# A change to a kernel

A Trainium2 kernel in raw Bass. Each change is traced through the code before it is run; then its result is given, and at the end why.

## The inputs

From the reference program:

~~~python
D_MODEL = 1024
BATCH = 1
SEQ = 1024
DEPTH = 2
DEC_BATCH = 8
DEC_SEQ = 4
PAST_LEN = 4096
PAGE_SIZE = 128
N_A_LAYERS = DEPTH // 2
N_B_LAYERS = DEPTH - N_A_LAYERS
D_CONV = D_MODEL
CONV_A_WIDTH = 31
HEAD_DIM = 64
N_HEADS = D_MODEL // HEAD_DIM
D_FF = ((8 * D_MODEL // 3 + 127) // 128) * 128
FFN_CONV_WIDTH = 3
Q_BLOCK = 128
SB_BIAS_INIT = -6.0
EPS = 1e-6
kernel_name = "yoco_conformer_stickbreaking_step"
_drawn_inputs = setup_inputs
def setup_inputs(seed: int = 0) -> dict:
    key = jax.random.key(seed)
    ks = iter(jax.random.split(key, 40))
    f32 = jnp.float32
    n_pages = PAST_LEN // PAGE_SIZE
    n_used = DEC_BATCH * n_pages
    n_pool = n_used + max(n_used // 4, 1)
    hd = N_HEADS * HEAD_DIM
    def nrm(shape, scale):
        return jax.random.normal(next(ks), shape, f32) * scale
    def gain(shape):
        return 1.0 + nrm(shape, 0.02)
    x_prompt = nrm((BATCH, SEQ, D_MODEL), 1.0)
    x_sample = nrm((DEC_BATCH, DEC_SEQ, D_MODEL), 1.0)
    state_conv_a = nrm((N_A_LAYERS, DEC_BATCH, CONV_A_WIDTH - 1, D_CONV), 0.5)
    state_ffn_conv = nrm((DEPTH, DEC_BATCH, FFN_CONV_WIDTH - 1, D_FF), 1.0)
    cache_k = nrm((n_pool, PAGE_SIZE, N_HEADS, HEAD_DIM), 1.0)
    cache_v = nrm((n_pool, PAGE_SIZE, N_HEADS, HEAD_DIM), 1.0)
    perm = jax.random.permutation(next(ks), n_pool)
    page_table = perm[:n_used].reshape(DEC_BATCH, n_pages).astype(jnp.int32)
    return {
        'x_prompt': x_prompt,
        'x_sample': x_sample,
        'state_conv_a': state_conv_a,
        'state_ffn_conv': state_ffn_conv,
        'cache_k': cache_k,
        'cache_v': cache_v,
        'page_table': page_table,
        'norm_mix_pre': gain((DEPTH, D_MODEL)),
        'norm_mix_post': gain((DEPTH, D_MODEL)),
        'norm_ffn_pre': gain((DEPTH, D_MODEL)),
        'norm_ffn_post': gain((DEPTH, D_MODEL)),
        'conv_w_glu': nrm((N_A_LAYERS, D_MODEL, 2 * D_CONV), D_MODEL ** -0.5),
        'conv_b_glu': nrm((N_A_LAYERS, 2 * D_CONV), 0.02),
        'conv_w_dw': nrm((N_A_LAYERS, CONV_A_WIDTH, D_CONV), CONV_A_WIDTH ** -0.5),
        'conv_b_dw': nrm((N_A_LAYERS, D_CONV), 0.02),
        'conv_ln_g': gain((N_A_LAYERS, D_CONV)),
        'conv_ln_b': nrm((N_A_LAYERS, D_CONV), 0.02),
        'conv_w_out': nrm((N_A_LAYERS, D_CONV, D_MODEL), D_CONV ** -0.5),
        'conv_b_out': nrm((N_A_LAYERS, D_MODEL), 0.02),
        'kv_norm': gain((D_MODEL,)),
        'w_k': nrm((D_MODEL, hd), D_MODEL ** -0.5),
        'w_v': nrm((D_MODEL, hd), D_MODEL ** -0.5),
        'w_q': nrm((N_B_LAYERS, D_MODEL, hd), D_MODEL ** -0.5),
        'w_o': nrm((N_B_LAYERS, hd, D_MODEL), hd ** -0.5),
        'sb_bias': SB_BIAS_INIT + nrm((N_B_LAYERS, N_HEADS), 0.1),
        'ffn_w_gate': nrm((DEPTH, D_MODEL, D_FF), D_MODEL ** -0.5),
        'ffn_w_up': nrm((DEPTH, D_MODEL, D_FF), D_MODEL ** -0.5),
        'ffn_w_dw': nrm((DEPTH, FFN_CONV_WIDTH, D_FF), FFN_CONV_WIDTH ** -0.5),
        'ffn_w_down': nrm((DEPTH, D_FF, D_MODEL), D_FF ** -0.5),
    }
def setup_inputs(seed=0):
    import zlib
    import numpy as np
    out = dict(_drawn_inputs(seed))
    spreads = {}
    factors = {'norm_ffn_post': 3.723, 'kv_norm': 2.83}
    for name, (base, spread) in spreads.items():
        noise = np.random.default_rng([zlib.crc32(name.encode()), seed]).standard_normal(out[name].shape)
        drawn = base * np.exp(spread * noise) if base else spread * noise
        out[name] = __import__('jax').numpy.asarray(drawn.astype(out[name].dtype))
    for name, factor in factors.items():
        out[name] = (out[name] * factor).astype(out[name].dtype)
    return out
~~~

## The kernel

This version passes the check below. Parts that the changes do not touch are left out, as marked.

~~~python
from contextlib import ExitStack
import concourse.bass as bass
from concourse import mybir
F32 = mybir.dt.float32
F32R = mybir.dt.float32r
I32 = mybir.dt.int32
ALU = mybir.AluOpType
ACT = mybir.ActivationFunctionType
ds = bass.ds
P = 128
D = 1024
KB = D // P
NP = 1024
DB, DQ = 8, 4
NS = DB * DQ
T = NP + NS
# ... lines 17 to 19 left out
CW = 31
ST = CW - 1
HEADS, HD = 16, 64
PAIRS = HEADS // 2
# ... lines 24 to 26 left out
NH = T // 2
HP1 = NP - NH
CH = [(0, 352), (352, 352), (704, 352)]
CW2 = NH // 2
(V_MIX_PRE, V_MIX_POST, V_FFN_PRE, V_FFN_POST, V_BGLU, V_BDW, V_LNG, V_LNB, V_BOUT, V_KV, V_DW) = (
    0, 2, 4, 6, 8, 10, 11, 12, 13, 14, 15)
NV = V_DW + CW
RING = 2
PE_TAPS = (10, 10, 10, 10, 10, 10, 10, 16)
EV = 16
KR, VR = 6, 6
V_EARLY, V_LAG = 4, 8
CP = 4
def yoco_step(nc, ins, outs):
# ... lines 41 to 47 left out
    ROW = 4 * T
    H_AT, AR_AT = base, base + KB * ROW
    WT_AT = AR_AT + 30 * ROW
    TB_AT = WT_AT + 6 * 4096
# ... lines 52 to 63 left out
    xh = at("xh", [P, KB, T], F32R, AR_AT)
    xl = at("xl", [P, KB, T], F32R, AR_AT + 8 * ROW)
    mT = at("mT", [P, KB, T], F32, AR_AT + 16 * ROW)
# ... lines 67 to 70 left out
    WIN = ST + NP + 2
    UW = WIN + DB * (ST + DQ)
    UP = (UW + 7) // 8 * 8
# ... lines 74 to 80 left out
    def bench(name, n, shape=(P, NH)):
        return at(name, list(shape), F32, TB_AT + n * SL)
    xl32 = at("xl32", [P, KB, T], F32, AR_AT + 8 * ROW)
# ... lines 84 to 86 left out
    moA, moB = slots("moA", [P, KB, NH], F32, 48), slots("moB", [P, KB, NH], F32, 32)
# ... lines 88 to 98 left out
    m_out = [bench(f"m_out{j}", j) for j in range(2)]
    kbuf = [bench(f"kbuf{j}", j) for j in range(2)]
# ... lines 101 to 106 stand in the diff
    RW, RSW, QSW = 1032, 1032, DB * PAIRS * 32
    spot = [AR_AT]
# ... lines 109 to 150 left out
    wt = [at(f"wt{hh}", [P, 512], F32, TB_AT + hh * 2048) for hh in range(2)]
# ... lines 152 to 155 left out
    sq = [at(f"sq{k}", [P, T], F32, AR_AT + (8 + k) * ROW) for k in range(KB)]
    raw = [at(f"raw{j}", [P, KB, P], F32, WT_AT + j * 4096) for j in range(RING)]
    whi = [at(f"whi{j}", [P, KB, P], F32R, WT_AT + 8192 + j * 4096) for j in range(RING)]
    wlo = [at(f"wlo{j}", [P, KB, P], F32R, WT_AT + 16384 + j * 4096) for j in range(RING)]
    tmp = [at(f"tmp{j}", [P, T], F32, TB_AT + j * ROW) for j in range(2)]
    acc = at("acc", [P, T], F32, TB_AT + 2 * ROW)
    sig = at("sig", [P, T], F32, TB_AT)
# ... lines 163 to 166 left out
    spread = at("spread", [P, T], F32, TB_AT + 2 * ROW)
# ... lines 168 to 175 left out
    ident = tiny("ident", [P, P])
    mean1 = tiny("mean1", [P, P])
# ... lines 178 to 182 left out
    sqo = [slots(f"sqo{j}", [P, NH], F32, 56 + j) for j in range(2)]
    std = tiny("std", [P, 10])
    eps = tiny("eps", [P, 1])
    eps_k = tiny("eps_k", [P, 1])
    ssum = tiny("ssum", [P, TT + 1])
    vec = tiny("vec", [P, KB, NV])
# ... lines 189 to 194 left out
    with ExitStack() as ctx:
        PS = ctx.enter_context(nc.psum_tensor("PS", [P, 8, 512], F32))
        def sem(name):
            return ctx.enter_context(nc.semaphore(name))
# ... lines 199 to 206 left out
        w_hi, w_lo, w_used = sem("weights_hi_made"), sem("weights_lo_made"), sem("weights_used")
        ps_a = sem("psum_read_act")
        n_sq, n_mean, n_rt, n_rs = (sem(f"norm_{x}") for x in ("squares", "mean", "root", "scale"))
        m_sq, m_add, h_sq, h_add = (sem(x) for x in ("output_squares", "output_square_sums", "residual_squares", "residual_square_sums"))
        l_mc, f_g = sem("ln_mean_copied"), sem("ffn_gate_scaled")
        c_mean, c_rt, c_rs = sem("square_mean"), sem("root_of_mean"), sem("inverse_root")
        n_t, n_hi, n_lo = sem("scaled"), sem("scaled_hi"), sem("scaled_lo")
        p_t, p_h = sem("post_scaled"), sem("residual_added")
        tr_pe, tr_v = sem("transposed"), sem("transposes_read_dve")
        g_sig, g_ev, g_u, g_win, g_dg, g_tap, g_cin, g_cv, g_tr, g_tre, g_dve, g_out, g_of, g_ut = (sem(f"glu_{x}") for x in (
# ... lines 217 to 223 stand in the diff
        k_tr, k_te = sem("proj_transposed"), sem("proj_transposes_read")
        k_st = [sem(f"proj_stored{j}") for j in range(2)]
        k_tst = [sem(f"proj_token_stored{j}") for j in range(2)]
        a_ld = [sem(f"att_loaded{j}") for j in range(2)]
        a_z, a_sg, a_r, a_w, a_bm, a_pv, a_nb, a_one, a_mk = (sem(f"att_{x}") for x in (
            "scores", "gates", "remainders", "weights", "gate_masked", "outputs",
            "negated_bias", "ones", "mask_made"))
        t_full, t_read = sem("weights_in_turn_bank"), sem("turn_bank_read")
        h_kept, h_back = sem("residual_stored"), sem("residual_back")
        s_in, s_q, s_n, s_nv, s_na, s_np, s_nw, s_nt, s_wn, s_bias, s_tab = (sem(f"smp_{x}") for x in (
# ... lines 234 to 244 left out
        block = ctx.enter_context(nc.Block())
# ... lines 246 to 250 left out
        first, uses, at_t, released, done_by = {}, {}, 0, [], {"act": 0, "dve": 0, "gate": 0}
# ... lines 252 to 265 left out
        SIDE = ([("mean", c) for c in range(5)] + [("tail", j) for j in range(3)] + [("mean", 5), ("mean", 6)]
                + [("turn", i) for i in range(10)] + [("mean", 7)] + [("turn", i) for i in range(10, 20)] + [("rows", 1)]
# ... lines 268 to 274 stand in the diff
            sp.dma_start(raw[b][:, 0:nb, :], src).then_inc(w_raw[b], 16)
        def cols(w, n, k0=0, nb=KB):
            return w[k0 * P:(k0 + nb) * P, ds(n * P, P)].rearrange("(k p) n -> p k n", p=P)
        def split_hi(act, t, turn, b):
            act.wait_ge(w_raw[b], 16 * (turn + 1))
            act.wait_ge(w_used, t + 1)
            nc.scalar.copy(whi[b][:], raw[b][:]).then_inc(w_hi, 1)
        def split_lo(dve, t, b):
            dve.wait_ge(w_hi, t + 1)
            nc.vector.tensor_tensor(wlo[b][:], raw[b][:], whi[b][:].bitcast(F32), ALU.subtract).then_inc(w_lo, 1)
        def product(pe, t, b, s, nb, k0, hi, lo, chunks, start, stop, split=None):
# ... lines 286 to 404 left out
        def glu_pe(pe):
            def gate_or_value(m, b):
                if m >= 1:
                    pe.wait_ge((g_sig, g_ev)[b], m)
# ... lines 409 to 415 stand in the diff
                    a = EV - PE_TAPS[m] + j
                    mm = nc.tensor.matmul(PS[:, 6, :], diag(m, j), pair_sums(m)[:, a:a + 512], start=j == 0, stop=j == PE_TAPS[m] - 1)
                mm.then_inc(g_tap, 1)
            def states(m):
                pe.wait_ge(g_ut, m + 1)
                if m >= 1:
                    pe.wait_ge(g_tre, m)
# ... lines 423 to 429 left out
            def state_rows(r):
# ... lines 431 to 433 left out
                for k in range(4 * r, 4 * r + 4):
                    for j in range(2):
                        c0 = (k % 2) * 240 + j * 120
# ... lines 437 to 442 left out
            for m in range(KB):
                if m + 1 < KB:
                    gate_or_value(m + 1, 0)
# ... lines 446 to 457 stand in the diff
            return u[m % 2][:, WIN:UW].rearrange("p (b w) -> p b w", b=DB)
        def diag(m, j):
            if m % 2 == 0:
                return diag0[:, j, :]
            if j >= 14:
                return diag0[:, j - 14, :]
            return diag1[:, j, :] if j < 6 else diag2[:, j - 6, :]
        def second(m, n0, n1):
            return mT[:, KB - 1, n0:n1] if m < KB - 1 else u[(m + 1) % 2][:, n0:n1]
        def pair_sums(m):
            return second(m, 520, 520 + 527)
        def glu_act(act):
# ... lines 470 to 473 left out
            def diagonals(m, j0=0, j1=14):
                if m >= 2:
                    act.wait_ge(g_tap, m - 1 if j0 == 0 else m)
                for j in range(j0, min(j1, PE_TAPS[m])):
                    a = EV - PE_TAPS[m] + j
                    ins_ = nc.scalar.activation(diag(m, j), ident[:], ACT.Copy, scale=wz[:, m, a:a + 1])
                ins_.then_inc(g_dg, 1)
            def gate(m):
# ... lines 482 to 484 left out
                for c, (c0, w) in enumerate(CH):
                    ins_ = nc.scalar.activation(sig[:, c0:c0 + w], ps(0, c, w), ACT.Sigmoid, bias=vec[:, m, V_BGLU + 1:V_BGLU + 2])
                ins_.then_inc(g_sig, 1)
            def value(m):
# ... lines 489 to 491 left out
                for c, (c0, w) in enumerate(CH):
                    ins_ = nc.scalar.activation(val[:, c0:c0 + w], ps(1, c, w), ACT.Identity, bias=vec[:, m, V_BGLU:V_BGLU + 1])
# ... lines 494 to 502 left out
            def first_taps(m):
                us = u[m % 2]
                if m < KB - 1:
                    act.wait_ge(g_sd, m + 1)
                    nc.scalar.activation(mT[:, m, NP:T], mT[:, m, NP:T], ACT.Identity, bias=vec[:, m, V_BDW:V_BDW + 1])
                else:
                    act.wait_ge(g_u, m + 1)
                    act.wait_ge(g_cv, m)
                    act.wait_ge(g_tap, m)
                nc.scalar.activation(second(m, 0, 513), us[:, 0:1025:2], ACT.Copy, scale=vec[:, m, V_DW:V_DW + 1]).then_inc(g_fa, 1)
# ... lines 513 to 520 stand in the diff
                if m >= 1:
                    act.wait_ge(g_of, m)
                nc.scalar.copy(ustg[0:ST, 0, :], PS[0:ST, 7, 0:P])
                nc.scalar.copy(ustg[:, 1:3, :], PS[0:120, 7, P:3 * P].rearrange("p (j n) -> p j n", j=2)).then_inc(g_tre, 1)
            def state_rows_out(r):
                act.wait_ge(st_pe, r + 1)
                for j in range(2):
                    k = 4 * r + 2 * j
                    ins_ = nc.scalar.copy(stA[:, k:k + 2, :], PS[:, 6 + j, 0:480].rearrange("p (k v) -> p k v", k=2))
# ... lines 530 to 542 left out
            for m in range(KB):
# ... lines 544 to 546 left out
                    gate(m + 1)
                    split_hi(act, 2 * m + 4, m + 2, 0)
# ... lines 549 to 555 stand in the diff
                    diagonals(KB - 1, 14, 16)
                if m + 1 < KB:
# ... lines 558 to 562 left out
        def glu_pool(pool):
            for m in range(KB):
                pool.wait_ge(g_tre, m + 1)
                pool.dma_start(oc_p[0, 0][:, m * P:(m + 1) * P], ustg[0:ST, 0, :]).then_inc(g_out, 16)
                for j in range(2):
                    pool.dma_start(oc_s[0].rearrange("b s d -> (b s) d")[120 * j:120 * j + 120, m * P:(m + 1) * P],
                                   ustg[:, j + 1, :]).then_inc(g_out, 16)
# ... lines 570 to 596 stand in the diff
                dve.wait_ge(g_sig, m + 1)
                dve.wait_ge(g_ev, m + 1)
                if m >= 2:
                    dve.wait_ge(g_tap, m - 1)
                    dve.wait_ge(g_ut, m - 1)
                nc.vector.tensor_tensor(us[:, ST:ST + NP], val[:, 0:NP], sig[:, 0:NP], ALU.mult)
                nc.vector.tensor_tensor(windows(m)[:, :, ST:ST + DQ], val[:, NP:T].rearrange("p (b q) -> p b q", b=DB),
# ... lines 604 to 610 stand in the diff
                if m == KB - 1:
# ... lines 612 to 620 stand in the diff
                for a in range(EV):
                    paired = a - (EV - 1 - n)
                    if a == 1:
                        dve.wait_ge(g_fa, 2 * m + 1)
# ... lines 625 to 634 left out
                    if 0 <= paired < n:
                        if paired == 0:
                            dve.wait_ge(g_cin, m + 1)
                            dve.wait_ge(g_z, m + 1)
                        else:
                            own(2)
                        tap_into(both, pair_sums(m)[:, paired:paired + 512], wz[:, m, paired:paired + 1])
# ... lines 642 to 684 stand in the diff
                c = slice(half * NH, half * NH + NH)
# ... lines 686 to 706 stand in the diff
                dve.wait_ge(l_mc, 1)
            for k in range(KB):
                block = two(mT[:, k, cols_])
                mean = PS[:, 0:2, 0:CW2] if half == 0 else two(mean_h1[:])
                nc.vector.tensor_tensor(block, block, mean, ALU.subtract).then_inc(l_xc, 1)
# ... lines 712 to 740 stand in the diff
        def ln_act(act, half, k0, k1):
            cols_ = slice(half * NH, half * NH + NH)
            for k in range(k0, k1):
                act.wait_ge(l_t, KB * half + k + 1)
                nc.scalar.activation(xl32[:, k, cols_], mT[:, k, cols_], ACT.Silu, bias=vec[:, k, V_LNB:V_LNB + 1],
                                     scale=vec[:, k, V_LNG:V_LNG + 1]).then_inc(n_t, 1)
                act.wait_ge(n_t, KB * (1 + half) + k + 1)
                nc.scalar.copy(xh[:, k, cols_], xl32[:, k, cols_]).then_inc(n_hi, 1)
# ... lines 749 to 758 left out
        def two(ap):
            return ap.rearrange("p (c w) -> p c w", c=2)
# ... lines 761 to 812 left out
        def square_m(act, r, k, src, dst, bias=0.0):
            if k >= 2:
                act.wait_ge(m_add, 7 * r + max(1, k - 2))
            nc.scalar.activation(dst, src, ACT.Square, bias=bias).then_inc(m_sq, 1)
# ... lines 817 to 822 left out
        def square_h(act, w, k, half, ring, post=None):
# ... lines 824 to 834 left out
        def post(dve, p, k, src, gain, rs_, half):
            nc.vector.scalar_tensor_tensor(out=src, in0=src, scalar=vec[:, k, gain:gain + 1], in1=rs_[:],
                                           op0=ALU.mult, op1=ALU.mult).then_inc(p_t, 1)
            dve.wait_ge(p_t, KB * p + k + 1)
            h = hT[:, k, half * NH:half * NH + NH]
            nc.vector.tensor_tensor(h, h, src, ALU.add).then_inc(p_h, 1)
# ... lines 841 to 853 left out
        def x_plain_low(dve, a, k, half, gain, hi, lo):
            dve.wait_ge(n_hi, KB * a + k + 1)
            nc.vector.scalar_tensor_tensor(out=lo[:, k, :], in0=hT[:, k, half * NH:half * NH + NH], scalar=vec[:, k, gain:gain + 1],
                                           in1=hi[:, k, :].bitcast(F32), op0=ALU.mult, op1=ALU.subtract).then_inc(n_lo, 1)
        def x_blocks(dve, a, k0, k1, half, gain, rs_, hi, lo, lo32):
            for k in range(k0, k1):
                x_scaled(dve, k, half, gain, rs_, lo32)
                if k > k0:
                    x_low(dve, a, k - 1, hi, lo, lo32)
            x_low(dve, a, k1 - 1, hi, lo, lo32)
        def out_sp(sp, layer, half, n0=0):
            w = A["conv_w_out"][0] if layer == 0 else A["w_o"][0]
# ... lines 866 to 893 stand in the diff
                ins_ = nc.scalar.copy(dst, out2(use))
            ins_.then_inc(ps_a, 1)
        def out_act0(act, layer):
            if layer == 1:
                for k in range(KB):
                    nc.scalar.copy(xh[:, k, 0:NH], aT[:, k, 0:NH]).then_inc(n_hi, 1)
            for n in range(KB):
                if layer == 1 and n <= 1:
                    for k in range(4 * n, 4 * n + 4):
                        nc.scalar.copy(xh[:, k, NH:T], aT[:, k, NH:T]).then_inc(n_hi, 1)
# ... lines 904 to 918 stand in the diff
                    c = slice(half * NH, half * NH + NH)
                    dve.wait_ge(n_hi, KB * (X_OUT[1] + half) + k + 1)
                    nc.vector.tensor_tensor(xl[:, k, c], aT[:, k, c], xh[:, k, c].bitcast(F32), ALU.subtract).then_inc(n_lo, 1)
            if layer == 1:
                attention_low(0, 0, KB)
# ... lines 924 to 937 stand in the diff
        LOWS_IN = ((), (), (), (), (0, 1), (), (2, 3, 4), (5, 6, 7))
        def out_act1(act, layer):
            p, w, a = 4 * layer, 4 * layer, X_FFN[layer]
            def block(k):
                square_h(act, w, k, 0, sqh, p)
                x_plain_high(act, a, k, 0, p, V_FFN_PRE + layer, xfh)
            table("sqrt_and_others")
            for n in range(KB):
                t = first[f"out{layer}1"] + n
                act.wait_ge(w_used, t + 3)
                next_hi(act, t)
                out_evac(act, layer, 1, n)
                if n == 0:
                    root(act, "m", p, rs_m)
                for k in BLOCKS_IN[n]:
                    block(k)
            root(act, "h", w, rs_x)
        def out_dve1(dve, layer):
# ... lines 956 to 962 stand in the diff
                t = first[f"out{layer}1"] + n
                next_lo(dve, t)
                if n == 1:
                    inverse(dve, "m", p, rs_m)
                    read_by_act(dve, uses[f"out{layer}0"] + KB - 1)
# ... lines 968 to 983 left out
        def ffn_rows_pe(pe, layer, src, bank=6):
# ... lines 985 to 1002 left out
        def up_pe(pe, layer, half):
            t0, u0 = first[f"up{layer}{half}"], uses[f"up{layer}{half}"]
# ... lines 1005 to 1012 left out
        def up_act(act, layer, half):
            t0, u0 = first[f"up{layer}{half}"], uses[f"up{layer}{half}"]
# ... lines 1015 to 1019 left out
            for f in range(FB):
# ... lines 1021 to 1024 left out
                if half == 1:
                    act.wait_ge(f_cv, F - 1)
                    nc.scalar.copy(two(g[:, 2:2 + HP1]), out2(use, HP1 // 2))
                    nc.scalar.copy(g[:, 2 + HP1:GW].rearrange("p (b w) -> p b w", b=DB)[:, :, 2:6],
                                   PS[:, 2 * (use % 3) + 1, HP1 // 2:HP1 // 2 + NS].rearrange("p (b q) -> p b q", b=DB)).then_inc(ps_a, 1)
                if half == 1 and f == 0:
                    root(act, "m", p, acc0)
                    table("gelu_apprx_tanh_and_others")
# ... lines 1033 to 1039 stand in the diff
                    table("gelu_apprx_tanh_and_others")
                act.wait_ge(f_cv, F + 1)
                if F >= 1:
                    act.wait_ge(f_p, F)
# ... lines 1044 to 1050 stand in the diff
            t0, u0 = first[f"up{layer}{half}"], uses[f"up{layer}{half}"]
            p = 4 * layer + 1 + half
            def then(ins_):
                conv_steps[0] += 1
                ins_.then_inc(f_v, 1)
            def own(n=0):
                dve.wait_ge(f_v, conv_steps[0] - n)
# ... lines 1058 to 1066 left out
            for f in range(FB):
# ... lines 1068 to 1109 left out
                if half == 0 and 1 <= f <= 4:
                    add_m(dve, p, 2 * f - 2, acc0, sqo)
                    add_m(dve, p, 2 * f - 1, acc0, sqo)
                if half == 0 and f == 7:
                    inverse(dve, "m", p, acc0)
                if half == 1 and f == 1:
                    inverse(dve, "m", p, acc0)
# ... lines 1117 to 1123 stand in the diff
                dve.wait_ge(f_gel, F + 1)
                if half == 0:
                    then(nc.vector.tensor_tensor(gel[:], gel[:], rs_x[:], ALU.mult))
                    own()
                dve.wait_ge(w_used, t + 4)
                nc.vector.tensor_tensor(two(p_full(f)), two(gel[:]), out2(u0 + 2 * f + 1), ALU.mult).then_inc(f_p, 1)
# ... lines 1130 to 1142 left out
        def down_pe(pe, layer, half):
            t0, u0 = first[f"down{layer}{half}"], uses[f"down{layer}{half}"]
# ... lines 1145 to 1311 left out
        def evac_turned(act, i, use, scale=1.0):
# ... lines 1313 to 1427 left out
            def then(ins_):
                step[0] += 1
                ins_.then_inc(s_nv, 1)
            def own():
                dve.wait_ge(s_nv, step[0])
# ... lines 1433 to 1940 left out
        Y_ROWS = ([(ytok[t], t * P, P) for t in range(4)] + [(ytok[t], NH + t * P, P) for t in range(4)]
# ... lines 1942 to 2061 left out
        @block.tensor
        def _(pe):
# ... lines 2064 to 2072 stand in the diff
                up_pe(pe, 0, half)
                down_pe(pe, 0, half)
# ... lines 2075 to 2086 left out
        @block.scalar
        def _(act):
# ... lines 2089 to 2097 stand in the diff
            out_act1(act, 0)
            for half in range(2):
# ... lines 2100 to 2114 left out
        @block.vector
        def _(dve):
# ... lines 2117 to 2124 stand in the diff
            for half in range(2):
                up_dve(dve, 0, half)
# ... lines 2127 to 2183 left out
~~~

## The check

Each version is built for the chip and then run in the instruction-level simulator with its race detector on. The run must end, and the outputs must be finite and agree with the reference within bounds. A version can fail by a data race, a semaphore race, a deadlock, NaN or inf, wrong values, a read of memory that it has not written, or a refusal by the build. The simulator fills memory that was never written with NaN and refuses most reads of bytes that still belong to an earlier tile.

## Change 1, to the kernel above

~~~diff
--- before.py
+++ after.py
@@ -101,6 +101,7 @@
     sqm = [bench(f"sqm{j}", 2 + j) for j in range(2)]
     sqh = [bench(f"sqh{j}", 4 + j) for j in range(2)]
     mean_h1 = bench("mean_h1", 0)
+    scale_ln = [bench("scale_ln0", 2), bench("scale_ln1", 5)]
     rs_m, acc0, acc1 = bench("rs_m", 0), bench("acc0", 6), bench("acc1", 7)
     tok = [at(f"tok{j}", [P, 5, P], F32, TB_AT + 2 * SL + j * 2560) for j in range(2)]
     aT = at("aT", [P, KB, T], F32, H_AT)
@@ -217,7 +218,7 @@
             "sigmoid", "value_copied", "u", "window_states", "diagonals", "tap_sums", "tap_sums_copied", "conv", "state_transposed",
             "state_read", "vector_step", "state_stored", "state_buffer_free", "state_gathered"))
         g_z, g_wz, g_fa, g_sd = (sem(f"glu_{x}") for x in ("neighbours_added", "paired_taps", "first_taps", "samples_summed"))
-        l_m, l_xc, l_t, l_dg, l_rs, l_z, l_sq = (sem(f"ln_{x}") for x in ("mean", "centred", "scaled", "diagonal", "scale_spread", "sums_cleared", "squares_paired"))
+        l_m, l_xc, l_t, l_sq = (sem(f"ln_{x}") for x in ("mean", "centred", "scaled", "squares_paired"))
         f_cv, f_gel, f_p, f_hi, f_lo, f_v, f_st, f_ft = (sem(f"ffn_{x}") for x in (
             "conv", "gelu", "product", "product_hi", "product_lo", "vector_step", "rows_transposed", "rows_read"))
         m_st, m_ld = ([sem(f"ffn_output_{x}{j}") for j in range(2)] for x in ("stored", "back"))
@@ -268,7 +269,7 @@
                 + [("turn", i) for i in range(20, 32)] + [("mean", c) for c in range(8, 13)]
                 + [("tail", j) for j in range(3, 6)] + [("y", t) for t in range(10)])
         X_OUT, X_FFN, X_KV, X_Q = (1, 9), (3, 11), 5, 7
-        LN_Q, LN_SQ = 0, 0
+        glu_steps = [0]
         conv_steps = [0]
         def load_tile(sp, t, b, src, nb):
             sp.wait_ge(w_lo, t + 1)
@@ -409,7 +410,7 @@
                 product(pe, 2 * m + b, b, b, KB, 0, xh, xl, CH, True, True, 0)
             def taps(m):
                 pe.wait_ge(g_z, m + 1)
-                pe.wait_ge(g_dg, m + 1 if m < KB - 1 else KB + 1)
+                pe.wait_ge(g_dg, m + 1)
                 if m >= 1:
                     pe.wait_ge(g_cin, m)
                 for j in range(PE_TAPS[m]):
@@ -446,12 +447,71 @@
                 if m == 0:
                     pe.wait_ge(st_a, 2)
                     ffn_rows_pe(pe, 0, frow0, 7)
-                if m == KB - 1:
-                    ln_pe_mean(pe, 0, KB - 2)
-                taps(m)
-                if m + 1 < KB:
+                if m < KB - 1:
+                    taps(m)
                     gate_or_value(m + 1, 1)
+                else:
+                    ln_pe_mean(pe, 0, 0, KB - 2)
                 states(m)
+        LAST = ((0, 265), (265, 513)), ((0, 264), (264, 512))
+        def last_taps_pe(pe, h, j0, j1):
+            m, (n0, n1) = KB - 1, LAST[1][h]
+            if h == 0:
+                pe.wait_ge(g_z, KB)
+                pe.wait_ge(g_dg, KB + 1)
+                pe.wait_ge(g_cin, KB - 1)
+            for j in range(j0, j1):
+                mm = nc.tensor.matmul(PS[:, 6 - h, 0:n1 - n0], diag(m, j), pair_sums(m)[:, j + n0:j + n1], start=j == 0, stop=j == EV - 1)
+            if j1 == EV:
+                mm.then_inc(g_tap, 1)
+        def last_taps_out(act, h):
+            n0, n1 = LAST[1][h]
+            act.wait_ge(g_tap, KB + h)
+            if h == 0:
+                act.wait_ge(g_cv, KB - 1)
+            nc.scalar.activation(mT[:, KB - 1, 2 * n0 + 1:2 * n1:2], PS[:, 6 - h, 0:n1 - n0], ACT.Identity,
+                                 bias=vec[:, KB - 1, V_BDW:V_BDW + 1]).then_inc(g_cin, 1)
+        def glu_then(ins_):
+            glu_steps[0] += 1
+            ins_.then_inc(g_dve, 1)
+        def last_taps(dve, h, t0, t1):
+            m, (e0, e1), (o0, o1) = KB - 1, LAST[0][h], LAST[1][h]
+            for t in range(t0, t1):
+                if h == 0 and t <= 3:
+                    dve.wait_ge(g_fa, 2 * m + t - 1)
+                if t >= 4:
+                    dve.wait_ge(g_dve, glu_steps[0] - 1)
+                if t % 2 == 0:
+                    d, src = second(m, e0, e1), u[m % 2][:, t + 2 * e0:t + 2 * e1 - 1:2]
+                else:
+                    d, src = mT[:, m, 2 * o0:2 * o1:2], u[m % 2][:, t + 2 * o0:t + 2 * o1 - 1:2]
+                glu_then(nc.vector.scalar_tensor_tensor(out=d, in0=src, scalar=vec[:, m, V_DW + t:V_DW + t + 1], in1=d,
+                                                        op0=ALU.mult, op1=ALU.add))
+        def last_close(dve, h):
+            m, (o0, o1) = KB - 1, LAST[1][h]
+            odd, both = mT[:, m, 2 * o0:2 * o1:2], mT[:, m, 2 * o0 + 1:2 * o1:2]
+            dve.wait_ge(g_dve, glu_steps[0])
+            dve.wait_ge(g_cin, KB + h)
+            glu_then(nc.vector.tensor_tensor(both, both, second(m, o0 + 1, o1 + 1), ALU.subtract))
+            dve.wait_ge(g_dve, glu_steps[0])
+            glu_then(nc.vector.tensor_tensor(both, both, odd, ALU.subtract))
+            nc.vector.scalar_tensor_tensor(out=odd, in0=odd, scalar=vec[:, m, V_BDW:V_BDW + 1], in1=second(m, o0, o1),
+                                           op0=ALU.add, op1=ALU.add).then_inc(g_cv, 1)
+        def samples(dve, m, prods):
+            win = bass.AP(u[m % 2], WIN, [(UP, P), (ST + DQ, DB), (1, DQ), (1, CW)])
+            wv = bass.AP(vec, m * NV + V_DW, [(KB * NV, P), (0, DB), (0, DQ), (1, CW)])
+            dve.wait_ge(g_win, m + 1)
+            dve.wait_ge(g_u, m + 1)
+            glu_then(nc.vector.tensor_tensor(prods.rearrange("p (b q w) -> p b q w", b=DB, q=DQ), win, wv, ALU.mult))
+            dve.wait_ge(g_dve, glu_steps[0])
+            smp = mT[:, m, NP:T]
+            red = nc.vector.tensor_reduce(smp, prods.rearrange("p (s w) -> p s w", w=CW), mybir.AxisListType.X, ALU.add)
+            if m < KB - 1:
+                red.then_inc(g_sd, 1)
+            else:
+                glu_then(red)
+                dve.wait_ge(g_dve, glu_steps[0])
+                nc.vector.tensor_scalar(smp, smp, vec[:, m, V_BDW:V_BDW + 1], None, ALU.add).then_inc(g_sd, 1)
         def table(name):
             nc.scalar.preload_act_table_set(name)
         def windows(m):
@@ -513,8 +573,6 @@
                 nc.scalar.activation(mT[:, m, 0:NP:2], us[:, 1:1024:2], ACT.Copy, scale=vec[:, m, V_DW + 1:V_DW + 2]).then_inc(g_fa, 1)
             def taps_out(m):
                 act.wait_ge(g_tap, m + 1)
-                if m == KB - 1:
-                    act.wait_ge(g_cv, m)
                 nc.scalar.activation(mT[:, m, 1:NP:2], PS[:, 6, :], ACT.Identity, bias=vec[:, m, V_BDW:V_BDW + 1]).then_inc(g_cin, 1)
             def states_out(m):
                 act.wait_ge(g_tr, m + 1)
@@ -549,7 +607,8 @@
                 if m == 0:
                     act.wait_ge(f_st, 1)
                     nc.scalar.copy(fT[:, :, :], PS[:, 7, 0:19 * FB].rearrange("p (f r) -> p f r", f=FB)).then_inc(f_ft, 1)
-                taps_out(m)
+                if m < KB - 1:
+                    taps_out(m)
                 if m + 2 < KB:
                     diagonals(m + 2)
                 if m == KB - 2:
@@ -570,27 +629,8 @@
                 pool.wait_ge(g_out, 48 * (m + 1))
                 pool.sem_inc(g_of, 1)
         def glu_dve(dve):
-            steps = [0]
-            def then(ins_):
-                steps[0] += 1
-                ins_.then_inc(g_dve, 1)
             def own(n=0):
-                dve.wait_ge(g_dve, steps[0] - n)
-            def samples(m, prods):
-                win = bass.AP(u[m % 2], WIN, [(UP, P), (ST + DQ, DB), (1, DQ), (1, CW)])
-                wv = bass.AP(vec, m * NV + V_DW, [(KB * NV, P), (0, DB), (0, DQ), (1, CW)])
-                dve.wait_ge(g_win, m + 1)
-                dve.wait_ge(g_u, m + 1)
-                then(nc.vector.tensor_tensor(prods.rearrange("p (b q w) -> p b q w", b=DB, q=DQ), win, wv, ALU.mult))
-                own()
-                smp = mT[:, m, NP:T]
-                red = nc.vector.tensor_reduce(smp, prods.rearrange("p (s w) -> p s w", w=CW), mybir.AxisListType.X, ALU.add)
-                if m < KB - 1:
-                    red.then_inc(g_sd, 1)
-                else:
-                    then(red)
-                    own()
-                    nc.vector.tensor_scalar(smp, smp, vec[:, m, V_BDW:V_BDW + 1], None, ALU.add).then_inc(g_sd, 1)
+                dve.wait_ge(g_dve, glu_steps[0] - n)
             split_lo(dve, 2, 0)
             for m in range(KB):
                 us = u[m % 2]
@@ -604,7 +644,7 @@
                                         sig[:, NP:T].rearrange("p (b q) -> p b q", b=DB), ALU.mult).then_inc(g_u, 1)
                 if m < KB - 1:
                     split_lo(dve, 2 * m + 3, 1)
-                    samples(m, second(m, 0, NS * CW))
+                    samples(dve, m, second(m, 0, NS * CW))
                 dve.wait_ge(g_u, m + 1)
                 if m < KB - 1:
                     dve.wait_ge(g_sd, m + 1)
@@ -612,9 +652,11 @@
                     dve.wait_ge(g_tap, m)
                     dve.wait_ge(g_ut, m)
                 nc.vector.tensor_tensor(pair_sums(m), us[:, 1:1055:2], us[:, 2:1056:2], ALU.add).then_inc(g_z, 1)
+                if m == KB - 1:
+                    break
                 even, odd, both = second(m, 0, 513), mT[:, m, 0:NP:2], mT[:, m, 1:NP:2]
                 def tap_into(d, src, w):
-                    then(nc.vector.scalar_tensor_tensor(out=d, in0=src, scalar=w, in1=d, op0=ALU.mult, op1=ALU.add))
+                    glu_then(nc.vector.scalar_tensor_tensor(out=d, in0=src, scalar=w, in1=d, op0=ALU.mult, op1=ALU.add))
                 def weight(tap):
                     return vec[:, m, V_DW + tap:V_DW + tap + 1]
                 n = EV - PE_TAPS[m]
@@ -642,43 +684,41 @@
                     if a == 5 and 2 * m + 4 < first["out00"] + 2:
                         split_lo(dve, 2 * m + 4, 0)
                 own()
-                if n == 0:
-                    dve.wait_ge(g_cin, m + 1)
-                then(nc.vector.tensor_tensor(both, both, even[:, 1:513], ALU.subtract))
+                glu_then(nc.vector.tensor_tensor(both, both, even[:, 1:513], ALU.subtract))
                 own()
-                then(nc.vector.tensor_tensor(both, both, odd, ALU.subtract))
+                glu_then(nc.vector.tensor_tensor(both, both, odd, ALU.subtract))
                 nc.vector.scalar_tensor_tensor(out=odd, in0=odd, scalar=vec[:, m, V_BDW:V_BDW + 1], in1=even[:, 0:512],
                                                op0=ALU.add, op1=ALU.add).then_inc(g_cv, 1)
-            samples(KB - 1, sig[:, 0:NS * CW])
         PARTS = ((0, P), (P, P), (2 * P, P), (3 * P, P), (4 * P, NH - 4 * P))
-        def ln_pe_mean(pe, k0, k1, halves=(0, 1)):
+        def ln_pe_mean(pe, half, k0, k1):
+            bank = (0, 6)[half]
             for k in range(k0, k1):
-                if k == 0:
+                if k == 0 and half == 0:
                     pe.wait_ge(g_sig, KB)
+                if k == 0 and half == 1:
+                    pe.wait_ge(g_cin, KB)
+                    pe.wait_ge(g_tre, KB)
+                pe.wait_ge(g_cv, k + 1 if k < KB - 1 else KB + half)
+                if k == KB - 1 and half == 1:
+                    pe.wait_ge(g_sd, KB)
+                for c in range(2):
+                    mm = nc.tensor.matmul(PS[:, bank + c, 0:CW2], mean1[:], mT[:, k, half * NH + CW2 * c:half * NH + CW2 * c + CW2],
+                                          start=k == 0, stop=k == KB - 1)
+                if k == KB - 1:
+                    mm.then_inc(l_m, 1)
+        def ln_pe_squares(pe, half, k0, k1):
+            bank = (2, 6)[half]
+            for k in range(k0, k1, 2):
+                if k == 0 and half == 0:
                     pe.wait_ge(g_ev, KB)
-                pe.wait_ge(g_cv, k + 1)
-                for c in range(4):
-                    if k == KB - 1 and c == 2:
-                        pe.wait_ge(g_sd, k + 1)
-                    mm = nc.tensor.matmul(PS[:, c, 0:CW2], mean1[:], mT[:, k, CW2 * c:CW2 * c + CW2], start=k == 0, stop=k == KB - 1)
-                    if k == KB - 1 and c % 2 == 1:
-                        mm.then_inc(l_m, 1)
-        def ln_pe_sums(pe, half):
-            pe.wait_ge(l_z, 1 + half)
-            for k in range(0, KB, 2):
+                if k == 0 and half == 1:
+                    pe.wait_ge(l_mc, 1)
                 pe.wait_ge(l_sq, 4 * half + k // 2 + 1)
-                for j, (c0, w) in enumerate(PARTS):
-                    mm = nc.tensor.matmul(PS[0:w, 4 + 2 * half, j:j + 1], sq[k][:, half * NH + c0:half * NH + c0 + w], mean1[:, 0:1],
-                                          start=k == 0 and j == 0, stop=k == KB - 2 and j == 4, skip_group_check=True)
-            mm.then_inc(n_mean, 1)
-        def ln_pe_spread(pe, half):
-            pe.wait_ge(l_dg, 1 + half)
-            if half == 1:
-                pe.wait_ge(g_tre, KB)
-            for c in range(2):
-                mm = nc.tensor.matmul(PS[:, 4 + 2 * half + c, 0:CW2], mean1[:],
-                                      spread[:, half * NH + CW2 * c:half * NH + CW2 * c + CW2], start=True, stop=True)
-            mm.then_inc(l_rs, 1)
+                for c in range(2):
+                    c0 = half * NH + CW2 * c
+                    mm = nc.tensor.matmul(PS[:, bank + c, 0:CW2], mean1[:], sq[k][:, c0:c0 + CW2], start=k == 0, stop=k == KB - 2)
+                if k == KB - 2:
+                    mm.then_inc(n_mean, 1)
         def ln_act_squares(act, half):
             for k in range(KB):
                 act.wait_ge(l_xc, KB * half + k + 1)
@@ -686,21 +726,16 @@
                 nc.scalar.activation(sq[k][:, c], mT[:, k, c], ACT.Square).then_inc(n_sq, 1)
         def ln_act_mean(act):
             act.wait_ge(l_m, 2)
-            nc.scalar.copy(two(mean_h1[:]), PS[:, 2:4, 0:CW2]).then_inc(l_mc, 1)
-        def ln_act_root(act, half, q):
-            act.wait_ge(n_mean, q + 1)
-            bank, w = 4 + 2 * half, NH - 4 * P
-            nc.scalar.activation(std[:, 5 * half:5 * half + 4], PS[:, bank, 0:4], ACT.Sqrt, bias=eps_k[:, 0:1], scale=2.0 ** -20)
-            nc.scalar.activation(std[0:w, 5 * half + 4:5 * half + 5], PS[0:w, bank, 4:5], ACT.Sqrt, bias=eps_k[0:w, 0:1],
-                                 scale=2.0 ** -20).then_inc(n_rt, 1)
-        def ln_dve_centre(dve, half, s0):
+            nc.scalar.copy(two(mean_h1[:]), PS[:, 6:8, 0:CW2]).then_inc(l_mc, 1)
+        def ln_act_root(act, half):
+            act.wait_ge(n_mean, half + 1)
+            bank = (2, 6)[half]
+            nc.scalar.activation(two(scale_ln[half][:]), PS[:, bank:bank + 2, 0:CW2], ACT.Sqrt, bias=eps[:, 0:1]).then_inc(n_rt, 1)
+        def ln_dve_centre(dve, half):
             def squares_paired(k):
-                dve.wait_ge(n_sq, s0 + KB * half + k + 2)
+                dve.wait_ge(n_sq, KB * half + k + 2)
                 nc.vector.tensor_tensor(sq[k][:, cols_], sq[k][:, cols_], sq[k + 1][:, cols_], ALU.add).then_inc(l_sq, 1)
             cols_ = slice(half * NH, half * NH + NH)
-            if half == 1:
-                dve.wait_ge(g_cin, KB)
-            nc.vector.memset(PS[:, 4 + 2 * half, 0:5], 0.0).then_inc(l_z, 1)
             if half == 0:
                 dve.wait_ge(l_m, 1)
             else:
@@ -712,29 +747,18 @@
                 if k >= 3 and k % 2 == 1:
                     squares_paired(k - 3)
             squares_paired(KB - 2)
-            if half == 0:
-                split_lo(dve, 2 * KB + 1, 1)
-        def ln_dve_spread(dve, half, q):
-            w = NH - 4 * P
-            dve.wait_ge(n_rt, q + 1)
-            s = std[:, 5 * half:5 * half + 5]
-            nc.vector.reciprocal(s, s).then_inc(n_rs, 1)
-            dve.wait_ge(n_rs, q + 1)
-            nc.vector.tensor_tensor(spread[:, half * NH:half * NH + 4 * P].rearrange("p (t n) -> p t n", t=4),
-                                    bass.AP(ident, 0, [(P, P), (0, 4), (1, P)]),
-                                    bass.AP(std, 5 * half, [(10, P), (1, 4), (0, P)]), ALU.mult)
-            nc.vector.tensor_scalar(spread[:, half * NH + 4 * P:half * NH + NH], ident[:, 0:w], std[:, 5 * half + 4:5 * half + 5], None,
-                                    ALU.mult).then_inc(l_dg, 1)
+        def ln_dve_inverse(dve, half):
+            dve.wait_ge(n_rt, half + 1)
+            nc.vector.reciprocal(scale_ln[half][:], scale_ln[half][:]).then_inc(n_rs, 1)
+            dve.wait_ge(n_rs, half + 1)
         def ln_dve_scale(dve, half, k0, k1):
-            dve.wait_ge(l_rs, 1 + half)
             cols_ = slice(half * NH, half * NH + NH)
             def low(k):
                 dve.wait_ge(n_hi, KB * (1 + half) + k + 1)
                 nc.vector.tensor_tensor(xl[:, k, cols_], xl32[:, k, cols_], xh[:, k, cols_].bitcast(F32),
                                         ALU.subtract).then_inc(n_lo, 1)
             for k in range(k0, k1):
-                block = mT[:, k, cols_].rearrange("p (c w) -> p c w", c=2)
-                nc.vector.tensor_tensor(block, block, PS[:, 4 + 2 * half:6 + 2 * half, 0:CW2], ALU.mult).then_inc(l_t, 1)
+                nc.vector.tensor_tensor(mT[:, k, cols_], mT[:, k, cols_], scale_ln[half][:], ALU.mult).then_inc(l_t, 1)
                 if k > k0:
                     low(k - 1)
             low(k1 - 1)
@@ -866,28 +890,55 @@
             for n in range(n0, KB):
                 t = first[f"out{layer}{half}"] + n
                 load_tile(sp, t, t % RING, cols(w, n), KB)
+        def out_first_pair(pe):
+            t0 = first["out00"]
+            def block(n, k):
+                if k == 0:
+                    pe.wait_ge(w_lo, t0 + n + 3)
+                if n == 0:
+                    pe.wait_ge(n_lo, KB * X_OUT[0] + k + 1)
+                for wt, x in ((whi, xh), (whi, xl), (wlo, xh)):
+                    for c in range(2):
+                        mm = nc.tensor.matmul(PS[:, 2 * n + c, 0:CW2], wt[(t0 + n) % RING][:, k, :], x[:, k, CW2 * c:CW2 * c + CW2],
+                                              start=k == 0 and wt is whi and x is xh, stop=k == KB - 1 and wt is wlo)
+                if k == KB - 1:
+                    mm.then_inc(w_used, 1)
+            assert uses["out00"] % 3 == 0
+            for k in range(KB + 4):
+                if k < KB:
+                    block(0, k)
+                if k >= 4:
+                    block(1, k - 4)
         def out_pe(pe, layer, half):
             c0 = half * NH
+            if layer == 0 and half == 0:
+                out_first_pair(pe)
             for n in range(KB):
                 t, use = first[f"out{layer}{half}"] + n, uses[f"out{layer}{half}"] + n
-                if layer == 0 and half == 0 and n == 1:
-                    pe.wait_ge(l_mc, 1)
+                if layer == 0 and half == 0 and n <= 1:
+                    continue
+                if layer == 0 and half == 0 and n == 2:
+                    pe.wait_ge(g_cin, KB + 1)
                 half_product(pe, t, use, lambda k: xh[:, k, c0:c0 + NH], lambda k: xl[:, k, c0:c0 + NH],
                              made=X_OUT[layer] + half if n == 0 else None)
-                if layer == 0 and half == 0 and n == 2:
-                    ln_pe_sums(pe, 1)
                 if layer == 0 and half == 0 and n == 3:
-                    ln_pe_spread(pe, 1)
+                    ln_pe_mean(pe, 1, KB - 1, KB)
+                if layer == 0 and half == 0 and n == 5:
+                    ln_pe_squares(pe, 1, 0, KB)
                 if half == 1 and n == 0:
                     mean_pe(pe, "m", 4 * layer, acc0)
                 if half == 1 and n == 7:
                     mean_pe(pe, "h", 4 * layer, acc1)
+        def kept_a(layer, n):
+            return mT[:, n, 0:NH] if layer == 0 and n < 4 else moA[:, n, :]
+        def kept_b(layer, n):
+            return xl32[:, n, 0:NH] if layer == 0 else moB[:, n, :]
         def out_evac(act, layer, half, n):
             use = uses[f"out{layer}{half}"] + n
             bias = vec[:, n, V_BOUT:V_BOUT + 1] if layer == 0 else 0.0
             if half == 0:
                 square_m(act, 4 * layer, n, out2(use), two(sqm[n % 2][:]), bias)
-            dst = two((moA, moB)[half][:, n, :])
+            dst = two((kept_a, kept_b)[half](layer, n))
             if layer == 0:
                 ins_ = nc.scalar.activation(dst, out2(use), ACT.Identity, bias=bias)
             else:
@@ -904,15 +955,19 @@
                 t = first[f"out{layer}0"] + n
                 act.wait_ge(w_used, t + 3)
                 next_hi(act, t)
+                if layer == 0 and n == 7:
+                    ln_act(act, 1, 6, KB)
                 out_evac(act, layer, 0, n)
-                if layer == 0 and n == 0:
+                if layer == 0 and n == 3:
+                    ln_act_mean(act)
                     ln_act_squares(act, 1)
-                if layer == 0 and n == 2:
+                if layer == 0 and n == 5:
                     table("sqrt_and_others")
-                    ln_act_root(act, 1, LN_Q + 1)
+                    ln_act_root(act, 1)
                     table("silu_and_others")
-                if layer == 0 and n in (4, 5, 6):
-                    ln_act(act, 1, 3 * n - 12, min(3 * n - 9, KB))
+                    ln_act(act, 1, 0, 1)
+                if layer == 0 and n == 6:
+                    ln_act(act, 1, 1, 6)
         def out_dve0(dve, layer):
             def attention_low(half, k0, k1):
                 for k in range(k0, k1):
@@ -924,14 +979,26 @@
             for n in range(KB):
                 if layer == 1 and n <= 1:
                     attention_low(1, 4 * n, 4 * n + 4)
+                if layer == 0 and n == 0:
+                    last_taps(dve, 1, 12, 17)
                 next_lo(dve, first[f"out{layer}0"] + n)
+                if layer == 0 and n == 7:
+                    ln_dve_scale(dve, 1, 6, KB)
                 add_m(dve, 4 * layer, n, acc0, sqm)
                 if layer == 0 and n == 0:
-                    ln_dve_centre(dve, 1, LN_SQ)
+                    last_taps(dve, 1, 17, 23)
+                if layer == 0 and n == 1:
+                    last_taps(dve, 1, 23, CW)
+                    last_close(dve, 1)
                 if layer == 0 and n == 2:
-                    ln_dve_spread(dve, 1, LN_Q + 1)
-                if layer == 0 and n in (4, 5, 6):
-                    ln_dve_scale(dve, 1, 3 * n - 12, min(3 * n - 9, KB))
+                    samples(dve, KB - 1, sig[:, 0:NS * CW])
+                if layer == 0 and n == 3:
+                    ln_dve_centre(dve, 1)
+                if layer == 0 and n == 5:
+                    ln_dve_inverse(dve, 1)
+                    ln_dve_scale(dve, 1, 0, 1)
+                if layer == 0 and n == 6:
+                    ln_dve_scale(dve, 1, 1, 6)
             if layer == 1:
                 dve.sem_inc(n_t, 2 * KB)
         BLOCKS_IN = ((), (0,), (1, 2), (3, 4), (5,), (6, 7), (), ())
@@ -956,7 +1023,7 @@
             p, w, a = 4 * layer, 4 * layer, X_FFN[layer]
             gain = V_MIX_POST + layer
             def block(k):
-                post(dve, p, k, moA[:, k, :], gain, rs_m, 0)
+                post(dve, p, k, kept_a(layer, k), gain, rs_m, 0)
             def low(k):
                 x_plain_low(dve, a, k, 0, V_FFN_PRE + layer, xfh, xfl)
             for n in range(KB):
@@ -1033,7 +1100,7 @@
                 if layer == 0 and half == 0 and f == 0:
                     act.wait_ge(g_of, KB)
                 if half == 0 and f <= 3:
-                    square_m(act, p, 2 * f, moB[:, 2 * f, :], sqo[0][:])
+                    square_m(act, p, 2 * f, kept_b(layer, 2 * f), sqo[0][:])
                 if half == 0 and f == 6:
                     table("sqrt_and_others")
                     root(act, "m", p, acc0)
@@ -1044,7 +1111,7 @@
                 nc.scalar.activation(gel[:], cv[0][:], ACT.Gelu_apprx_tanh).then_inc(f_gel, 1)
                 next_hi(act, t + 1)
                 if half == 0 and f <= 3:
-                    square_m(act, p, 2 * f + 1, moB[:, 2 * f + 1, :], sqo[1][:])
+                    square_m(act, p, 2 * f + 1, kept_b(layer, 2 * f + 1), sqo[1][:])
                 act.wait_ge(f_p, F + 1)
                 nc.scalar.copy(p_hi(f), p_full(f)).then_inc(f_hi, 1)
         def up_dve(dve, layer, half):
@@ -1117,7 +1184,7 @@
                 if half == 0 and 8 <= f <= 15:
                     if f == 8:
                         read_by_act(dve, uses[f"out{layer}1"] + KB - 1)
-                    post(dve, p, f - 8, moB[:, f - 8, :], V_MIX_POST + layer, acc0, 1)
+                    post(dve, p, f - 8, kept_b(layer, f - 8), V_MIX_POST + layer, acc0, 1)
                 if half == 1 and 2 <= f <= 9:
                     part_back(dve, layer, 0, f - 2)
                     post(dve, p, f - 2, ring_e[f % 2][:], V_FFN_POST + layer, acc0, 0)
@@ -2064,9 +2131,15 @@
             pe.sem_inc(w_used, 2)
             load_pe(pe)
             glu_pe(pe)
-            ln_pe_mean(pe, KB - 2, KB)
-            ln_pe_sums(pe, 0)
-            ln_pe_spread(pe, 0)
+            last_taps_pe(pe, 0, 0, EV)
+            ln_pe_mean(pe, 0, KB - 2, KB - 1)
+            last_taps_pe(pe, 1, 0, 5)
+            ln_pe_mean(pe, 0, KB - 1, KB)
+            last_taps_pe(pe, 1, 5, EV)
+            ln_pe_squares(pe, 0, 0, 4)
+            ln_pe_mean(pe, 1, 0, 2)
+            ln_pe_squares(pe, 0, 4, KB)
+            ln_pe_mean(pe, 1, 2, KB - 1)
             out_pe(pe, 0, 0)
             out_pe(pe, 0, 1)
             for half in range(2):
@@ -2089,9 +2162,10 @@
             load_act(act)
             glu_act(act)
             table("sqrt_and_others")
-            ln_act_mean(act)
+            last_taps_out(act, 0)
             ln_act_squares(act, 0)
-            ln_act_root(act, 0, LN_Q)
+            last_taps_out(act, 1)
+            ln_act_root(act, 0)
             table("silu_and_others")
             ln_act(act, 0, 0, KB)
             out_act0(act, 0)
@@ -2117,8 +2191,13 @@
             dve.sem_inc(w_lo, 2)
             load_dve(dve)
             glu_dve(dve)
-            ln_dve_centre(dve, 0, LN_SQ)
-            ln_dve_spread(dve, 0, LN_Q)
+            last_taps(dve, 0, 2, CW)
+            last_close(dve, 0)
+            last_taps(dve, 1, 2, 5)
+            ln_dve_centre(dve, 0)
+            split_lo(dve, 2 * KB + 1, 1)
+            last_taps(dve, 1, 5, 12)
+            ln_dve_inverse(dve, 0)
             ln_dve_scale(dve, 0, 0, KB)
             out_dve0(dve, 0)
             out_dve1(dve, 0)
~~~

### Trace

1. Hunks, in order.
 - `scale_ln` is added at bench slots 2 and 5.
 - Semaphores `l_dg`, `l_rs`, `l_z` go. `glu_steps` replaces the local `steps`.
 - `taps` and `glu_pe` lose block 7. New `last_taps_pe` (banks 6, 5), `last_taps_out`, `last_taps`, `last_close` and a hoisted `samples` appear.
 - `taps_out` and the DVE loop stop short for m=7.
 - The LN mean becomes per half (banks 0-1 and 6-7), and the squares of the halves go to banks 2-3 and 6-7. The root goes straight into `scale_ln`, and the spread stage goes.
 - `out_first_pair` interleaves outputs 0 and 1. `kept_a` and `kept_b` move layer 0's outputs to `mT[:, n, 0:NH]` (n<4) and `xl32[:, n, 0:NH]`.
 - `out_act0`, `out_dve0` and the engine streams place half 1 between products.

2. Indices of the split block. NH=528. `LAST` gives half 0 evens 0..264 and odds 0..263, so mT columns 0..527. Half 1 gives evens 265..512 and odds 264..511, so columns 528..1023. Close h=1 reads `second(m, 265, 513)` and `second(m, 264, 512)`; element 264 was made by half 0. Close h=0 reads 0..264. At t=30, e1=513 the largest `u` index is 1054. Pair sums reach 15+512=527 columns. All fit.

3. Tap dependencies. Half 0 waits `g_fa` 15 at t=2 and 16 at t=3, matching first_taps(7). From t=4, `glu_steps[0] - 1` means tap t-2, same destination, is done. In half 1, t=5 comes after `ln_dve_centre`, which adds nothing to `g_dve`, so the count still covers t=3. Half 1's t=2 and 3 follow two `g_fa` waits already passed. `last_close` waits for all steps.

4. Counters. `g_tap`, `g_cin` and `g_cv` each reach 7 from m=0..6, then 8 and 9. `last_taps_out` waits `g_tap` 8, 9; `last_close` waits `g_cin` 8, 9; `ln_pe_mean` at k=7 waits `g_cv` 8 or 9. Half 1 also waits `g_sd` 8, raised by the biased sample sums. `n_sq`, `n_mean`, `n_rt` and `n_rs` keep base 0 because `LN_Q, LN_SQ = 0, 0` held.

5. Does bank 5 still hold value(7) when h=1 taps write it? PE waited `g_z` 8, which DVE raises only after `g_ev` 8. No. Bank 6: half 1's mean waits `g_cin` 8, so h=0 taps are copied, and `g_tre` 8 frees bank 7. Before output 2 writes banks 4-5, PE waits `g_cin` 9. Output 0 takes banks 0-1 and output 1 banks 2-3. `n_lo` 9 comes from DVE after it centred half 0 out of banks 0-1 and after `n_rt` 1, when ACT had read 2-3. Half 1's squares overwrite 6-7 after `l_mc`. No two engines share a bank unordered, which is what the Trainium skill's PSUM page requires.

6. Same-bank groups: mean and squares chains keep one open group per bank at a time, with `start=k == 0`. Squares step by 2 and stop at k=6. The interrupted h=1 tap group in bank 5 is not touched by the mean matmuls in banks 0-1. Accumulation bits hold.

7. Arithmetic of the root. Before, `scale=2^-20` with `eps_k` gave 1024/std after the reciprocal, and `mean1` supplied 1/1024. Now `mean1` makes the broadcast mean and `eps` is the bias. The tile name `eps_k` beside `eps`, with that scale, fits eps·2^-20. Who fills `eps` lies in left-out lines; it is an existing tile.

8. Slots. `scale_ln[0]` shares slot 2 with `sqm[0]`. ACT writes `sqm[0]` in `out_evac` 0 after `ln_act(act, 0, 0, KB)` waited every `l_t`, hence after DVE's reads. `scale_ln[1]` shares slot 5 with `sqh[1]`, first used in `out_act1` after half 1's silus. `sig` covers slots 0-1; its sample products are reduced before `g_sd` 8, and `mean_h1` follows `l_m` 2, which needs it. Half 0's `scale_ln` write follows `n_mean` 1, which PE raises after all last taps, so any diagonal kept in that area is dead.

9. `kept_a` n<4 writes `mT[:, n, 0:NH]`. Those columns were last read by half 0's silu on ACT itself, with `n_t` waited; half 1 uses columns 528 up. `moA[4..7]` may lie over `u` or diagonals: ACT reaches n=4 after waiting `l_m` 2, which requires `g_cv` 9 and `g_sd` 8, so taps and samples are finished.

10. `kept_b` writes `xl32[:, n, 0:NH]` in output half 1. PE's reads of `xl` half 0 ended with half 0's last product, and half 1 reads only the other columns. Could `p_hi(f)`, `p_full(f)`, `xfh` or `xfl` overwrite it before `post` at f=8+k? Their addresses are left out. In slots of 2112 bytes, `kept_b(k)` is at 16+2k, that is 2f at f=8+k; a layout of two slots per f would meet exactly after the read. Nothing printed shows a clash.

11. Streams for deadlock. PE: taps 0, mean k=6, five taps, mean k=7 on `g_cv` 8. ACT copies h=0 on `g_tap` 8, DVE closes, so PE proceeds. DVE then runs half 1's taps 2-4, centres half 0 on `l_m` 1; ACT squares on `l_xc`, PE sums on `l_sq`. ACT copies h=1 on `g_tap` 9, which PE raised before the squares. No cycle.

12. Output loop. `first["out00"]` is 16: n=0 waits `w_lo` 19, n=1 waits 20, and splits 16 and 17 exist (17 by the moved `split_lo`). DVE closes h=1 at n=1, samples at n=2; PE's mean k=7 follows n=3; ACT copies the mean at n=3; DVE centres on `l_mc`. PE output 5 needs tile 21, whose low half DVE would make at n=3 before centring. Squares follow n=5, and the root is at ACT n=5. At n=7 both engines do blocks 6-7 before the evacuation and `add_m`; DVE's `low` waits `n_hi` from ACT's matching `ln_act`. Every wait has an earlier producer.

13. Operands: strided fp32 SBUF and PSUM views, one PSUM input per DVE instruction. `last_taps_out` is Identity, a filler function. Legal.

14. Forecast: no fault is established. The riskiest access is `kept_b` over `xl32`, ordered by PE's finished half 0 and the `post` at f=8+k; its later neighbours are unseen. A pass is expected.

Verdict before the run: it passes the check (chance of passing: 80 in 100).

### Result

The version passed the check. It also gave the right result on a Trainium2 chip.

## Why change 1 passed

A near version failed with a data race:

~~~text
RaceCondition: Single-core race (core 0)
WRITE(moA_66) without proper synchronization with prior op WRITE(u0_56) which is DVE instruction #429, but this WRITE is only synchronized with DVE instructions through #424.
[cut]
~~~

From that version to this one (the hunks that bear on the fault; 5 others are left out):

~~~diff
--- before.py
+++ after.py
@@ -930,4 +930,8 @@
                 if half == 1 and n == 7:
                     mean_pe(pe, "h", 4 * layer, acc1)
+        def kept_a(layer, n):
+            return mT[:, n, 0:NH] if layer == 0 and n < 4 else moA[:, n, :]
+        def kept_b(layer, n):
+            return xl32[:, n, 0:NH] if layer == 0 else moB[:, n, :]
         def out_evac(act, layer, half, n):
             use = uses[f"out{layer}{half}"] + n
@@ -935,5 +939,5 @@
             if half == 0:
                 square_m(act, 4 * layer, n, out2(use), two(sqm[n % 2][:]), bias)
-            dst = two((moA, moB)[half][:, n, :])
+            dst = two((kept_a, kept_b)[half](layer, n))
             if layer == 0:
                 ins_ = nc.scalar.activation(dst, out2(use), ACT.Identity, bias=bias)
@@ -1020,5 +1024,5 @@
             gain = V_MIX_POST + layer
             def block(k):
-                post(dve, p, k, moA[:, k, :], gain, rs_m, 0)
+                post(dve, p, k, kept_a(layer, k), gain, rs_m, 0)
             def low(k):
                 x_plain_low(dve, a, k, 0, V_FFN_PRE + layer, xfh, xfl)
~~~

The tightest place is where layer 0's first outputs are parked. Splitting block 7 leaves half 1's taps running on DVE while output half 0 is already being evacuated. For m = KB - 1, `second` returns `u[(m + 1) % 2]`, which is `u[0]`, so every even tap in `last_taps(dve, 1, ...)` writes u0 as late as n == 1. `samples` still follows at n == 2.

In the near version `out_evac` wrote `moA[:, n, :]` for every n. Its message names WRITE(moA_66) against WRITE(u0_56), DVE instruction #429, with ACT's write ordered only through #424. The two tiles therefore share bytes. #429 is likely an even tap of half 1; the message does not print which.

`return mT[:, n, 0:NH] if layer == 0 and n < 4 else moA[:, n, :]` moves the four early outputs to mT columns 0 to 527, already consumed by half 0's Silu on the same engine. From n = 4 moA is safe: at n == 3 `ln_act_mean` waits `l_m` 2, whose matmul waited `g_cv` 9 and `g_sd` 8, after every tap and sample. `post` reads back through the same `kept_a`. The ordering rule comes from the message, the waits from the code.

The trace in hindsight. The forecast was right. Step 9 decided it: it placed outputs 0 to 3 in mT and tied moA[4..7] to `l_m` 2, `g_cv` 9 and `g_sd` 8. 

Step 9 only said moA "may lie over `u`"; the near run's message settles that overlap. Step 14 ranked `kept_b` as riskiest, whereas the near run broke first at moA. Step 10 rested on left-out addresses, and the split of tile 21 in step 12 on the left-out body of `next_lo`; the pass shows no fault at either place. Step 12 also noted that both engines take blocks 6-7 before the evacuation and `add_m` at n == 7.

To carry over. When a split stage keeps writing a buffer while a later stage's outputs start, check that each early output goes to bytes already dead, and that the first output put into the shared space follows a wait covering the stage's last write and last read there.
